# A change to a kernel

A Trainium2 kernel in raw Bass. Each change is traced through the code before it is run; then its result is given, and at the end why.

## The inputs

From the reference program:

~~~python
D_MODEL = 1024
BATCH = 1
SEQ = 512
DEPTH = 1
DEC_BATCH = 8
DEC_SEQ = 8
PAST_LEN = 4096
PAGE_SIZE = 128
PLE_DIM = 256
MIX_WIDTH = D_MODEL
MLSTM_WIDTH = MIX_WIDTH // 2
MLSTM_HEADS = 4
MLSTM_DH = MLSTM_WIDTH // MLSTM_HEADS
MLSTM_CHUNK = 64
POOL_WIDTH = MIX_WIDTH - MLSTM_WIDTH
POOL_WINDOWS = (2, 4, 8, 16)
POOL_GROUPS = len(POOL_WINDOWS)
POOL_GDIM = POOL_WIDTH // POOL_GROUPS
POOL_BUF = max(POOL_WINDOWS) - 1
IN_COLS = 4 * MLSTM_WIDTH + 2 * MLSTM_HEADS + POOL_WIDTH
N_EXPERTS = 64
TOP_K = 8
N_EXPERT_GROUPS = 8
TOPK_GROUPS = 4
EXPERT_FF = 256
SHARED_FF = 256
ROUTED_SCALE = 2.5
MOE_BLOCK = 1024
NORM_EPS = 1e-6
kernel_name = "hymba_mlstm_pool_moe_ple_step"
~~~

The reference program's inputs, by name, type and shape:

~~~text
x_prompt: float32 [1, 512, 1024]
x_sample: float32 [8, 8, 1024]
p_prompt: float32 [1, 1, 512, 256]
p_sample: float32 [1, 8, 8, 256]
state_C: float32 [1, 8, 4, 128, 128]
state_n: float32 [1, 8, 4, 128]
state_m: float32 [1, 8, 4]
state_pool: float32 [1, 8, 15, 512]
norm_mix_g: float32 [1, 1024]
w_in: float32 [1, 1024, 2568]
b_igate: float32 [1, 4]
b_fgate: float32 [1, 4]
head_norm_g: float32 [1, 512]
w_pool: float32 [1, 4, 128, 128]
pool_scale: float32 [1, 512]
w_out: float32 [1, 1024, 1024]
norm_ffn_g: float32 [1, 1024]
router_w: float32 [1, 1024, 64]
router_bias: float32 [1, 64]
ex_w1: float32 [1, 64, 1024, 256]
ex_w3: float32 [1, 64, 1024, 256]
ex_w2: float32 [1, 64, 256, 1024]
sh_w1: float32 [1, 1024, 256]
sh_w3: float32 [1, 1024, 256]
sh_w2: float32 [1, 256, 1024]
norm_ple_g: float32 [1, 1024]
w_ple_gate: float32 [1, 1024, 1024]
w_ple_proj: float32 [1, 256, 1024]
final_norm_g: float32 [1024]
~~~

## The kernel

This version passes the check below. Parts that the changes do not touch are left out, as marked.

~~~python
from contextlib import ExitStack
import concourse.bass as bass
# ... lines 3 to 15 stand in the diff
    g = []
    for i in range(NT):
        g += [(("x1T", i, 0), "v"), (("x1T", i, 1), "s")]
    g += [(("g", 0), "v"), (("g", 1), "v")]
    g += [(("q", j, n), "s") for j in range(H) for n in range(2)]
# ... lines 21 to 44 left out
    g += wo(0) + wo(1) + norm2(0) + wo(2) + shared(0) + norm2(1) + wo(3) + shared(1) + norm2(2)
    g += wo(4) + shared(2) + norm2(3)
    g += [(("pT", i), "s") for i in range(NT)]
    g += shared(3) + norm2(4)
    g += [(("pj", i, n), "s") for i in range(2) for n in range(2)]
# ... lines 50 to 57 stand in the diff
                 norm_ffn_g, router_w, router_bias, ex_w1, ex_w3, ex_w2, sh_w1, sh_w3, sh_w2,
                 norm_ple_g, w_ple_gate, w_ple_proj, final_norm_g,
                 y_prompt, y_sample, C_prompt, n_prompt, m_prompt, pool_prompt,
                 C_sample, n_sample, m_sample, pool_sample):
    _, SEQ, DM = x_prompt.shape
    NB, DS, _ = x_sample.shape
    H = state_C.shape[2]
    NE = ex_w1.shape[1]
    FF = ex_w1.shape[3]
    PLE = p_prompt.shape[3]
    R = state_pool.shape[2]
    NP_ = SEQ // P
    NT = NP_ + 1
    NS = NB * DS
    T = SEQ + NS
    TH = T // 2
    KT = DM // P
    MW = H * P
    DE = P + 1
    ROWS = [P] * NP_ + [NS]
# ... lines 78 to 81 left out
    K = 8
    PASSES = -(-T // P)
    NEX = NE + 2
    assert (SEQ, NS, DM, H, NE, FF, PLE, R) == (512, 64, 1024, 4, 64, 256, 256, 15)
# ... lines 86 to 90 left out
    with ctx:
        def sb(name, shape, dt=F32):
            return ctx.enter_context(nc.sbuf_tensor(name, shape, dt))
        def sem(name):
            return ctx.enter_context(nc.semaphore(name))
# ... lines 96 to 102 stand in the diff
        mixT = mixpj[:, 0:KT * T].rearrange("p (c t) -> p c t", t=T)
        proj = mixpj[:, :].rearrange("p (i n) -> p i n", n=DM)
        ring = sb("ring", [P, 2, KT * 512])
        g_a = sb("g_a", [P, DM])
        g_b = sb("g_b", [P, DM])
        ident = sb("ident", [P, P])
        tri = sb("tri", [P, P])
        before = sb("before", [P, P])
        onesf = sb("onesf", [P, P])
        iotaf = sb("iotaf", [P, P])
        iotap = sb("iotap", [P, P])
        small = sb("small", [P, 32])
        eps_c, neg_half = small[:, 0:1], small[:, 1:2]
        gate_b = small[:, 2:3]
        hn_g = small[:, 4:8]
# ... lines 118 to 123 stand in the diff
        used = {"mixer": 0, "experts": 0}
        def carve(phase, n, at=None):
            if at is None:
                at = used[phase]
                used[phase] += n
                assert used[phase] <= ARENA
            return arena[:, at:at + n], at
        def mx(n):
            return carve("mixer", n)[0]
        def ex(n):
            return carve("experts", n)[0]
# ... lines 135 to 191 left out
        for _ in range(2):
            w13.append(ex(2 * KT * FF).rearrange("p (w c f) -> p w c f", w=2, f=FF))
            w2s.append(ex(2 * DM).rearrange("p (c n) -> p c n", n=DM))
        xg = [ex(DM) for _ in range(2)]
# ... lines 196 to 207 stand in the diff
        rbias = ex(NE)
        rw = arena[:, og_at:og_at + KT * NE].rearrange("p (c e) -> p c e", e=NE)
        p_at = og_at + KT * NE
        ptile = arena[:, p_at:p_at + NT * PLE].rearrange("p (i n) -> p i n", n=PLE)
# ... lines 212 to 227 stand in the diff
        bank = [ctx.enter_context(nc.psum_tensor(f"bank{k}", [P, 512], F32)) for k in range(8)]
        s_x = [sem(f"s_xin{i}") for i in range(NT)]
        s_small = sem("s_small")
        s_ga, s_gb = sem("s_ga"), sem("s_gb")
        s_ring = [sem("s_ring0"), sem("s_ring1")]
        s_wg = sem("s_wg")
        s_state = sem("s_state")
        s_c0 = sem("s_c0")
        s_const = sem("s_const")
        filled = sem("filled")
# ... lines 238 to 243 stand in the diff
        s_dif, s_exp, s_msk, s_pt = sem("s_dif"), sem("s_exp"), sem("s_msk"), sem("s_pt")
        s_difs, s_exps, s_msks, s_vb, s_place = (sem(n) for n in ("s_difs", "s_exps", "s_msks", "s_vb", "s_place"))
        s_sqh, s_var, s_pw, s_ha = sem("s_sqh"), sem("s_var"), sem("s_pw"), sem("s_ha")
        s_stat = sem("s_stat")
        s_sh, s_p, s_rt = sem("s_sh"), sem("s_p"), sem("s_rt")
        s_x1 = sem("s_x1")
        s_silu_sh, s_hsh = sem("s_silu_sh"), sem("s_hsh")
        s_xsd = [sem("s_xsd0"), sem("s_xsd1")]
        s_sel0 = sem("s_sel0")
        s_np = sem("s_np")
        s_carried = sem("s_carried")
        s_w13 = [sem("s_w13a"), sem("s_w13b")]
        s_w2 = [sem("s_w2a"), sem("s_w2b")]
        s_gather = [sem("s_gather0"), sem("s_gather1")]
        s_scatter = [sem("s_scatter0"), sem("s_scatter1")]
        (s_cols, s_onehot, s_index, s_h, s_xgT0, s_out1, s_silu, s_xgT1, s_hT, s_out0,
# ... lines 260 to 267 stand in the diff
        GROUPS = psum_groups(NT, H, KT)
        AT = {key: n for n, (key, _) in enumerate(GROUPS)}
        ORD, seen = {}, {"v": 0, "s": 0}
        for key, e in GROUPS:
            seen[e] += 1
            ORD[key] = (e, seen[e])
        def free_bank(pe, *key):
# ... lines 275 to 278 left out
            return bank[g % 8]
        def full_bank(eng, *key):
            eng.wait_ge(filled, AT[key] + 1)
            return bank[AT[key] % 8]
        def after(eng, *key):
            eng.wait_ge(filled, AT[key] + 1)
        def wait_drained(eng, *key):
            e, n = ORD[key]
            eng.wait_ge(drained[e], n)
        progress = {"v": 0, "s": 0}
        def drain(e, ins, *key):
            progress[e] += 1
            assert ORD[key] == (e, progress[e]), (key, ORD[key], progress[e])
            ins.then_inc(drained[e], 1)
# ... lines 293 to 306 left out
        def _(sp):
            xin = [x_prompt[0, P * i:P * i + P, :] for i in range(NP_)] + [x_sample.rearrange("b t d -> (b t) d")]
            sp.dma_start(x[:, 0, :], xin[0]).then_inc(s_x[0], 16)
            sp.dma_start(g_a[:, :], bc(norm_mix_g[0])).then_inc(s_ga, 16)
            for i in range(1, NT):
                sp.dma_start(x[0:ROWS[i], i, :], xin[i]).then_inc(s_x[i], 16)
            wi = w_in[0].rearrange("(p c) n -> p c n", c=KT)
            sp.wait_ge(s_const, 1)
# ... lines 315 to 347 left out
            sp.dma_start(g_b[:, :], bc(norm_ffn_g[0])).then_inc(s_gb, 16)
# ... lines 349 to 379 left out
            sp.dma_start(rw, router_w[0].rearrange("(p c) e -> p c e", c=KT)).then_inc(s_rt, 16)
            sp.dma_start(rbias, bc(router_bias[0])).then_inc(s_rt, 16)
            def load_expert(j, w1, w3, w2, s13, s2):
                sp.dma_start(w13[j][:, 0], w1.rearrange("(p c) f -> p c f", c=KT)).then_inc(s13, 16)
                sp.dma_start(w13[j][:, 1], w3.rearrange("(p c) f -> p c f", c=KT)).then_inc(s13, 16)
# ... lines 385 to 390 left out
            sp.wait_ge(s_xs, NT)
            sp.dma_start(g_a[:, :], bc(norm_ple_g[0])).then_inc(s_ga, 16)
            for i in range(NT):
                if i == NT - 1:
                    load_chunk("pj")
                sp.wait_ge(s_xs, NT + i + 1)
# ... lines 397 to 402 stand in the diff
            sp.wait_ge(s_np, 1)
            passes = sp.value_load(np_i[0:1, 0:1], min_val=1, max_val=PASSES)
            with sp.Fori(2, passes * NE, 2) as n:
                for j in range(2):
                    e = sp.snap((n + j) % NE)
                    sp.wait_ge(s_mm1, n + j - 1)
                    sp.dma_start(w13[j][:, 0], ex_w1[0, bass.ds(e, 1)].rearrange("a (p c) f -> p (a c) f", c=KT)
                                 ).then_inc(s_w13[j], 16)
                    sp.dma_start(w13[j][:, 1], ex_w3[0, bass.ds(e, 1)].rearrange("a (p c) f -> p (a c) f", c=KT)
                                 ).then_inc(s_w13[j], 16)
# ... lines 413 to 418 stand in the diff
                sp.dma_start(yout[i], og[i % 2][0:ROWS[i], :]).then_inc(s_yo[i % 2], 16)
            sp.wait_ge(s_yo[0], 16 * 3)
            sp.wait_ge(s_yo[1], 16 * 2)
        @block.gpsimd
        def _(pool):
            n_step = [0]
            def link(ins):
                n_step[0] += 1
                ins.then_inc(pool_step, 1)
                pool.wait_ge(pool_step, n_step[0])
            pool.memset(wg, 0.0).then_inc(s_const, 1)
            pool.memset(eps_c, EPS)
            pool.memset(neg_half, -0.5)
# ... lines 432 to 439 left out
            pool.affine_select(out=ident[:, :], in_=ident[:, :], compare_op=ALU.not_equal, fill=1.0, base=0,
                               pattern=[[-1, P]], channel_multiplier=1).then_inc(s_const, 1)
# ... lines 442 to 445 left out
            pool.affine_select(out=tri[:, :], in_=tri[:, :], compare_op=ALU.is_ge, fill=0.0, base=0,
                               pattern=[[1, P]], channel_multiplier=-1)
            pool.affine_select(out=before[:, :], in_=before[:, :], compare_op=ALU.is_ge, fill=0.0, base=-1,
                               pattern=[[1, P]], channel_multiplier=-1)
            pool.affine_select(out=sel4, in_=sel4, compare_op=ALU.not_equal, fill=1.0, base=0,
                               pattern=[[-1, H], [0, P]], channel_multiplier=1)
            link(pool.affine_select(out=bmask[:, 0:NB], in_=bmask[:, 0:NB], compare_op=ALU.is_ge, fill=0.0, base=0,
                                    pattern=[[-DS, NB]], channel_multiplier=1))
            pool.affine_select(out=bmask[:, 0:NB], in_=bmask[:, 0:NB], compare_op=ALU.is_ge, fill=0.0, base=DS - 1,
                               pattern=[[DS, NB]], channel_multiplier=-1)
            bd3 = bd.rearrange("p (b t) -> p b t", t=DS)
            pool.affine_select(out=bd3, in_=tri[0:NS, 0:NS].rearrange("p (b t) -> p b t", t=DS),
# ... lines 458 to 467 stand in the diff
                r = ROWS[i]
                pool.wait_ge(s_sq, count + i + 1)
# ... lines 470 to 475 stand in the diff
                if g == 0:
                    wait_drained(pool, "buf")
                else:
                    pool.wait_ge(s_pooled, g)
                src = uext[:, g, :]
                at = 0
                for k in range(g + 1):
# ... lines 483 to 485 left out
                    ins = pool.tensor_tensor(dst[:, at:EXT], src[:, at:EXT], src[:, at - w:EXT - w], ALU.add)
# ... lines 487 to 499 left out
            pool.tensor_tensor(Ds, Ds, bd.unsqueeze(1).to_broadcast([NS, H, NS]), ALU.mult).then_inc(s_msks, 1)
            for n, (r, i0, i1) in enumerate(((P, 0, NP_), (NS, NP_, NT))):
                pool.wait_ge(s_var, n + 1)
                nh = neg_half[0:r, :].unsqueeze(2).to_broadcast([r, i1 - i0, H])
                pool.tensor_tensor(fac[0:r, 3, i0:i1, :], fac[0:r, 2, i0:i1, :], nh, ALU.pow).then_inc(s_pw, 1)
            wait_drained(pool, "haT", NT - 1)
            pool.wait_ge(s_stat, 16 * STORES)
# ... lines 507 to 528 stand in the diff
                pool.wait_ge(s_index, base + n)
                wait_on_its_own()
                pool.indirect_dma_start(xg[b], None, xs_dram,
                                        bass.IndirectOffsetOnAxis(slot[k][:, 0:1], 0),
                                        bounds_check=T - 1, oob_is_err=False).then_inc(s_gather[b], 16)
            pool.wait_ge(s_np, 1)
            passes = pool.value_load(np_i[0:1, 0:1], min_val=1, max_val=PASSES)
            with pool.Fori(0, passes, 1) as r:
                gather(r * NEX, 1, 0, 0)
                gather(r * NEX, 2, 1, 1)
                with pool.Fori(0, NE, 4) as n:
                    for j in range(4):
                        pool.wait_ge(s_pxt, r * (NE + 1) + n + (j + 1))
# ... lines 542 to 569 stand in the diff
                r = ROWS[i]
                act.activation(junk[0:r, :], x[0:r, i, :], ACT.Square, accum_out=ss[0:r, i:i + 1]).then_inc(s_sq, 1)
                act.wait_ge(s_sq, n)
            for i in range(NT + 1):
                if i < NT:
                    act.wait_ge(s_x[i], 16)
                    square(i, i + 1)
                if i >= 1:
                    b = full_bank(act, "x1T", i - 1, 1)
                    r = ROWS[i - 1]
                    drain("s", act.copy(xT[:, 4:8, tok(i - 1)], b[:, :].rearrange("p (c t) -> p c t", t=P)[:, :, 0:r]),
# ... lines 581 to 585 left out
            for j in range(H):
                for n in range(2):
                    b = full_bank(act, "q", j, n)
                    drain("s", act.mul(qT[:, j, TH * n:TH * n + TH], b[:, 0:TH], float(P) ** -0.5), "q", j, n)
# ... lines 590 to 592 left out
            for j in range(H):
                for n in range(2):
                    b = full_bank(act, "k", j, n)
                    drain("s", act.copy(kT[:, j, TH * n:TH * n + TH], b[:, 0:TH]), "k", j, n)
            act.wait_ge(s_small, 16 * 5)
            for j in range(H):
                for n in range(2):
                    b = full_bank(act, "mix", j, n)
                    drain("s", act.activation(mixT[:, H + j, TH * n:TH * n + TH], b[:, 0:TH], ACT.Copy,
                                              scale=pl_s[:, j:j + 1]), "mix", j, n)
            b = full_bank(act, "pp")
            drain("s", act.copy(ppo, b[0:R, :]), "pp")
            b = full_bank(act, "ps")
            drain("s", act.copy(pso, b[0:NS, :]), "ps")
            for h in range(H):
# ... lines 608 to 612 left out
                drain("s", act.activation(so[:, h, :], b[:, :], ACT.Tanh, scale=0.5), "o", h)
                for i in range(NP_):
                    b = full_bank(act, "num", h, i)
                    drain("s", act.copy(nb[:, i, h, :], b[:, 0:DE]), "num", h, i)
# ... lines 617 to 624 left out
            for h in range(H):
                b = full_bank(act, "Cp", h)
                drain("s", act.copy(Cp[:, h, :], b[:, 0:DE]), "Cp", h)
            b = full_bank(act, "kns")
            drain("s", act.copy(kws, b[0:NS, :].rearrange("p (h d) -> p h d", d=P)), "kns")
            b = full_bank(act, "o", 4)
            drain("s", act.activation(so[0:NS, 4, :], b[0:NS, :], ACT.Tanh, scale=0.5), "o", 4)
            b = full_bank(act, "nT")
            drain("s", act.copy(numT, b[:, 0:H * NS].rearrange("p (h t) -> p h t", t=NS)), "nT")
            b = full_bank(act, "nTt")
            drain("s", act.copy(nb[0:NS, NP_, :, 0:P], b[0:NS, :].rearrange("p (h d) -> p h d", d=P)), "nTt")
            wait_drained(act, "nTt")
            for h in range(H):
                ins = act.activation(junk[0:NS, 0:P], nb[0:NS, NP_, h, 0:P], ACT.Square,
                                     accum_out=fac[0:NS, 0, NP_, h:h + 1])
# ... lines 640 to 643 left out
            drain("s", act.copy(nout[0:H, P:2 * P], b[0:H, P:2 * P]), "nout")
# ... lines 645 to 647 left out
            def x2t(i):
                r = ROWS[i]
                b = full_bank(act, "x2T", i, 1)
                drain("s", act.copy(xT[:, 4:8, tok(i)], b[:, :].rearrange("p (c t) -> p c t", t=P)[:, :, 0:r]),
                      "x2T", i, 1)
                b = full_bank(act, "r", i)
                drain("s", act.activation(sc_[0:r, i, :], b[0:r, 0:NE], ACT.Tanh, scale=0.5), "r", i)
# ... lines 655 to 658 left out
            def sht(i):
                r = ROWS[i]
                b = full_bank(act, "shT", i)
                drain("s", act.copy(hT[:, :, 0:r], b[:, 0:2 * P].rearrange("p (c t) -> p c t", t=P)[:, :, 0:r]),
# ... lines 663 to 677 left out
            for i in range(NT):
                b = full_bank(act, "pT", i)
                r = ROWS[i]
                drain("s", act.copy(pT[:, :, tok(i)], b[:, 0:2 * P].rearrange("p (c t) -> p c t", t=P)[:, :, 0:r]),
# ... lines 682 to 684 left out
            def pj(i):
                r = ROWS[i]
                for n in range(2):
                    b = full_bank(act, "pj", i, n)
                    drain("s", act.copy(proj[0:r, i, 512 * n:512 * n + 512], b[0:r, :]), "pj", i, n)
# ... lines 690 to 694 left out
            def xg_half(base, n, b):
                act.wait_ge(s_pxt, base + n)
                act.copy(xgT[b][:, 4:8, :], bank[1][:, :].rearrange("p (c t) -> p c t", t=P)).then_inc(s_xgT1, 1)
            act.wait_ge(s_np, 1)
            passes = act.value_load(np_i[0:1, 0:1], min_val=1, max_val=PASSES)
            with act.Fori(0, passes, 1) as r:
                xg_half(r * (NE + 1), 1, 0)
                with act.Fori(0, NE, 4) as n:
                    for j in range(4):
# ... lines 704 to 706 left out
                        act.activation(hs, bank[2][:, 0:FF], ACT.Silu).then_inc(s_silu, 1)
                        xg_half(r * (NE + 1) + n, j + 2, 1 - b)
                        act.wait_ge(s_pht, blk)
                        act.copy(hT, bank[4][:, 0:2 * P].rearrange("p (c t) -> p c t", t=P)).then_inc(s_hT, 1)
                        act.wait_ge(s_mm2, blk)
# ... lines 712 to 733 stand in the diff
            def link(ins):
                n_step[0] += 1
                ins.then_inc(dve_step, 1)
                dve.wait_ge(dve_step, n_step[0])
            def swizzled(row, r):
                return row[0:r, :].rearrange("t (c p) -> t p c", p=P)
            def normalise(i, dst, g, count):
                r = ROWS[i]
                dve.wait_ge(s_rstd, count + i + 1)
                dve.scalar_tensor_tensor(out=swizzled(dst, r), in0=x[0:r, i, :].rearrange("t (p c) -> t p c", c=KT),
                                         scalar=rstd[0:r, i:i + 1],
                                         in1=g[0:r, :].rearrange("t (p c) -> t p c", c=KT),
                                         op0=ALU.mult, op1=ALU.mult).then_inc(s_xs, 1)
            def turned(key, i):
                b = full_bank(dve, key, i, 0)
                r = ROWS[i]
                drain("v", dve.tensor_copy(xT[:, 0:4, tok(i)],
# ... lines 751 to 760 left out
            for n in range(2):
# ... lines 762 to 764 left out
                drain("v", dve.tensor_scalar(r_f[:, c], b[32:32 + H, 0:TH], gate_b[32:32 + H, :], None, ALU.add),
# ... lines 766 to 771 left out
            dve.wait_ge(s_const, 3)
# ... lines 773 to 788 left out
            dve.wait_ge(s_const, 3)
            for j in range(H):
                for n in range(2):
# ... lines 792 to 799 left out
                    drain("v", ins, "u", j, n)
# ... lines 801 to 804 left out
            drain("v", ins, "buf")
# ... lines 806 to 824 left out
            for i in range(NT):
                b = full_bank(dve, "v", i)
                r = ROWS[i]
                drain("v", dve.tensor_copy(v[0:r, i, :, 0:P], b[0:r, :].rearrange("p (h d) -> p h d", d=P)), "v", i)
# ... lines 829 to 833 left out
            drain("v", dve.tensor_copy(anat[0:NS, :, NP_, :], nat[0:NS, :, NP_, :]), "nat")
# ... lines 835 to 837 left out
            for h in range(H):
# ... lines 839 to 842 left out
                for j in range(NP_):
                    dve.tensor_scalar(D[:, BLK[j]:BLK[j + 1]], b[:, P * j:SEQ], anat[:, 0, j, h:h + 1], 0.0,
                                      ALU.subtract, ALU.max).then_inc(s_dif, 1)
                dve.wait_ge(s_dif, NP_ * h + NP_)
                drain("v", dve.memset(small[0:1, 30:31], 0.0), "Mb", h)
                if h:
                    after(dve, "num", h - 1, NP_ - 1)
                for j in range(NP_):
                    b = full_bank(dve, "S", h, j)
                    dve.wait_ge(s_msk, NP_ * h + j + 1)
                    drain("v", dve.tensor_tensor(PT[:, BLK[j]:BLK[j + 1]], b[:, 0:SEQ - P * j],
                                                 D[:, BLK[j]:BLK[j + 1]], ALU.mult), "S", h, j)
                wait_drained(dve, "S", h, NP_ - 1)
                dve.memset(small[0:1, 30:31], 0.0).then_inc(s_pt, NP_)
            def factors(n, r, i0, i1):
# ... lines 858 to 865 left out
                dve.tensor_scalar(f[2], f[2], 1.0 / P, EPS, ALU.mult, ALU.add).then_inc(s_var, 1)
                dve.wait_ge(s_pw, n + 1)
                link(dve.scalar_tensor_tensor(out=f[5], in0=f[3], scalar=0.5, in1=f[1], op0=ALU.mult, op1=ALU.mult))
            for k in range(2):
# ... lines 870 to 875 left out
                drain("v", dve.tensor_copy(fwb[:, hh2, :], ms[:, :, 2 * NS:2 * NS + NB]), "Ms", k)
# ... lines 877 to 880 left out
            drain("v", dve.tensor_tensor(PTs, b[0:NS, 0:H * NS].rearrange("p (h t) -> p h t", t=NS), Ds, ALU.mult), "Ss")
            for h in range(H):
# ... lines 883 to 885 left out
                drain("v", dve.tensor_tensor(kw[:, h % 2], b[:, :].rearrange("p (j d) -> p j d", d=P),
# ... lines 887 to 891 left out
            drain("v", dve.tensor_copy(C0[:, :, :, P], b[:, 0:NB * H].rearrange("p (b h) -> p b h", h=H)), "n0")
# ... lines 893 to 895 left out
            drain("v", ins, "nqs")
            wait_drained(dve, "nqs")
            link(dve.tensor_reduce(nb[0:NS, NP_, :, P], nq9, AX.X, ALU.add))
            for h in range(H):
# ... lines 900 to 904 left out
                for c in range(3):
# ... lines 906 to 911 left out
                    drain("v", ins, "C", h, c)
            wait_drained(dve, "nTt")
            factors(1, NS, NP_, NT)
            def turn_ha(i):
                b = full_bank(dve, "haT", i)
                r = ROWS[i]
                drain("v", dve.tensor_tensor(
# ... lines 919 to 935 left out
            def add_x(key, i):
                r = ROWS[i]
                for n in range(2):
                    b = full_bank(dve, key, i, n)
                    c = slice(512 * n, 512 * n + 512)
                    drain("v", dve.tensor_tensor(x[0:r, i, c], b[0:r, :], x[0:r, i, c], ALU.add), key, i, n)
                wait_drained(dve, key, i, 1)
            def x1(i):
                add_x("wo", i)
                dve.memset(small[0:1, 30:31], 0.0).then_inc(s_x1, 1)
# ... lines 946 to 950 left out
            def x2t(i):
# ... lines 952 to 957 left out
                drain("v", dve.tensor_tensor(hh[0:r, :], b[0:r, FF:2 * FF], hs[0:r, :], ALU.mult), "sh", i)
                wait_drained(dve, "sh", i)
                dve.memset(small[0:1, 30:31], 0.0).then_inc(s_hsh, 1)
# ... lines 961 to 1002 left out
            dve.wait_ge(s_const, 4)
# ... lines 1004 to 1019 left out
            link(dve.tensor_tensor(by_group(t1_), by_group(t1_), spread(g4[6]), ALU.add))
            for i in range(NT):
                dve.max(top[:, i, :], t1_[:, i, :])
            link(dve.memset(small[0:1, 30:31], 0.0))
            for i in range(NT):
                dve.match_replace(out=t2_[:, i, :], in_to_replace=top[:, i, :], in_values=t1_[:, i, :],
                                  imm_value=2 * NEG)
            link(dve.memset(small[0:1, 30:31], 0.0))
            link(dve.tensor_tensor(sel_, t1_, t2_, ALU.not_equal))
            link(dve.tensor_tensor(gt_, sc_, sel_, ALU.mult))
            link(dve.tensor_reduce(g4[7][:, :, 0], gt_, AX.X, ALU.add))
            link(dve.reciprocal(g4[7][:, :, 1], g4[7][:, :, 0]))
            link(dve.memset(sel_[NS:P, NP_, :], 0.0))
# ... lines 1033 to 1084 stand in the diff
                one_hot(r * NEX, 2, 1, 1)
                index(r * NEX, 1, 0)
                index(r * NEX, 2, 1)
                xg_half(r * (NE + 1), 1, 0)
                with dve.Fori(0, NE, 4) as n:
                    for j in range(4):
                        b = j % 2
                        blk = r * NE + n + (j + 1)
                        one_hot(r * NEX + n, j + 3, b, n + (j + 2))
                        dve.wait_ge(s_silu, blk)
                        dve.scalar_tensor_tensor(out=hh, in0=bank[2][:, FF:2 * FF], scalar=gate[j][:, 0:1], in1=hs,
# ... lines 1096 to 1098 left out
                        dve.wait_ge(s_mm2, blk)
                        dve.wait_ge(s_scatter[b], r * (NE // 2 * 16) + n * 8 + (j // 2 + 1) * 16)
                        dve.tensor_copy(og[b][:, 512:DM], bank[6][:, :]).then_inc(s_out1, 1)
                dve.wait_ge(s_onehot, r * NEX + NEX)
                dve.tensor_scalar(iotap[:, :], iotap[:, :], float(P), None, ALU.add).then_inc(s_place, 1)
# ... lines 1104 to 1107 left out
            def embed(i):
                r = ROWS[i]
                wait_drained(dve, "gt", i, 1)
                g = gsig[i % 2][0:r, :]
                link(dve.scalar_tensor_tensor(out=g, in0=g, scalar=1.0, in1=proj[0:r, i, :],
# ... lines 1113 to 1140 stand in the diff
                r = ROWS[i]
                for n in range(2):
                    b = free_bank(pe, key, i, n)
                    for c in range(4):
                        s = (4 * n + c) * P
                        ins = pe.transpose(b[:, P * c:P * c + r], src[0:r, s:s + P], ident[0:r, 0:r])
                    ins.then_inc(filled, 1)
# ... lines 1148 to 1151 left out
            pe.wait_ge(s_const, 2)
            for i in range(NT):
                pe.wait_ge(s_xs, i + 1)
# ... lines 1155 to 1162 left out
            for name in ("q", "k", "u"):
                chunk_in(pe, name)
                w = chunk(name).rearrange("p (c n) -> p c n", n=512)
                for j in range(H):
                    for n in range(2):
                        b = free_bank(pe, name, j, n)
                        reduce_over(b[:, 0:TH], lambda c: w[:, c, P * j:P * j + P],
                                    lambda c: xT[:, c, TH * n:TH * n + TH], KT).then_inc(filled, 1)
# ... lines 1171 to 1296 left out
            def norm2(i):
                r = ROWS[i]
                pe.wait_ge(s_xs, NT + i + 1)
# ... lines 1300 to 1303 left out
                reduce_over(b[0:r, 0:NE], lambda c: xT[:, c, tok(i)], lambda c: rw[:, c, :], KT).then_inc(filled, 1)
# ... lines 1305 to 1358 left out
            b = free_bank(pe, "pos")
            for i in range(NT + 1):
                for k in range(min(i + 1, NT)):
                    ins = pe.matmul(b[:, NE * i:NE * i + NE], before[:, :] if k == i else onesf[:, :], sel_[:, k, :],
                                    start=(k == 0), stop=(k == min(i, NT - 1)))
# ... lines 1364 to 1372 stand in the diff
                pe.wait_ge(s_gather[b], gathers)
                for c in range(8):
                    ins = pe.transpose(bank[c // 4][:, P * (c % 4):P * (c % 4) + P], xg[b][:, P * c:P * c + P],
                                       ident[:, :])
                ins.then_inc(s_pxt, 1)
            wait_drained(pe, "pos")
            wait_drained(pe, "pj", NT - 1, 1)
            pe.wait_ge(s_np, 1)
            passes = pe.value_load(np_i[0:1, 0:1], min_val=1, max_val=PASSES)
            with pe.Fori(0, passes, 1) as r:
                pick(r * NEX, 1, 0)
                pe.wait_ge(s_index, r * NEX + 1)
                pick(r * NEX, 2, 1)
                turn_rows(r * HG + 16, 0)
                with pe.Fori(0, NE, 4) as n:
                    for j in range(4):
# ... lines 1389 to 1402 left out
                        pe.wait_ge(s_index, r * NEX + n + (j + 2))
                        pick(r * NEX + n, j + 3, b)
                        pe.wait_ge(s_hT, blk)
                        pe.wait_ge(s_w2[b], r * (NE // 2 * 16) + n * 8 + (j // 2 + 1) * 16)
                        for half in range(2):
                            for c in range(2):
                                ins = pe.matmul(bank[5 + half][:, :], hT[:, c, :],
                                                w2s[b][:, c, 512 * half:512 * half + 512], start=(c == 0),
                                                stop=(c == 1))
                        ins.then_inc(s_mm2, 1)
            pe.wait_ge(s_out0, passes * NE)
            pe.wait_ge(s_out1, passes * NE)
# ... lines 1415 to 1424 stand in the diff
                    chunk_in(pe, f"gt{n}")
                    b = free_bank(pe, "gt", i, n)
                    w = chunk(f"gt{n}").rearrange("p (c n) -> p c n", n=512)
                    reduce_over(b[0:r, :], lambda c: xT[:, c, tok(i)], lambda c: w[:, c, :], KT
# ... lines 1429 to 1458 left out
~~~

## The check

Each version is built for the chip and then run in the instruction-level simulator with its race detector on. The run must end, and the outputs must be finite and agree with the reference within bounds. A version can fail by a data race, a semaphore race, a deadlock, NaN or inf, wrong values, a read of memory that it has not written, or a refusal by the build. The simulator fills memory that was never written with NaN and refuses most reads of bytes that still belong to an earlier tile.

## Change 1, to the kernel above

~~~diff
--- before.py
+++ after.py
@@ -3,13 +3,14 @@
 from concourse import mybir
 F32 = mybir.dt.float32
 I32 = mybir.dt.int32
+BF16 = mybir.dt.bfloat16
 ALU = mybir.AluOpType
 ACT = mybir.ActivationFunctionType
 AX = mybir.AxisListType
 P = 128
 EPS = 1e-6
 NEG = -1e30
-FAR = 100000
+FAR = 1 << 14
 ROUTED_SCALE = 2.5
 WINDOWS = (2, 4, 8, 16)
 def psum_groups(NT, H, KH):
@@ -50,8 +51,11 @@
     g += shared(4)
     g += [(("pj", i, n), "s") for i in range(2, NT) for n in range(2)]
     g += [(("pos",), "v")]
-    for i in range(NT):
-        g += [(("x3T", i, 0), "v"), (("x3T", i, 1), "s"), (("gt", i, 0), "s"), (("gt", i, 1), "s")]
+    for i in range(NT + 1):
+        if i < NT:
+            g += [(("x3T", i, 0), "v"), (("x3T", i, 1), "s")]
+        if i:
+            g += [(("gt", i - 1, 0), "s"), (("gt", i - 1, 1), "s")]
     return g
 def decoder_step(nc, x_prompt, x_sample, p_prompt, p_sample, state_C, state_n, state_m, state_pool,
                  norm_mix_g, w_in, b_igate, b_fgate, head_norm_g, w_pool, pool_scale, w_out,
@@ -96,7 +100,7 @@
         def tok(i):
             return slice(P * i, P * i + ROWS[i])
         xs_dram = nc.dram_tensor("xs_dram", [T, DM], F32).ap()
-        ex_dram = nc.dram_tensor("ex_dram", [T * K, DM], F32).ap()
+        y_dram = nc.dram_tensor("y_dram", [T + P, DM], F32).ap()
         x = sb("x", [P, NT, DM])
         xT = sb("xT", [P, KT, T])
         mixpj = sb("mixpj", [P, NT * DM])
@@ -118,6 +122,8 @@
         pl_s = small[:, 8:12]
         ss = sb("ss", [P, NT])
         rstd = sb("rstd", [P, NT])
+        ssf = sb("ssf", [P, NT])
+        rstdf = sb("rstdf", [P, NT])
         junk = sb("junk", [P, DM])
         ARENA = 25503
         arena = sb("arena", [P, ARENA])
@@ -196,12 +202,15 @@
         xgT = [ex(DM).rearrange("p (c t) -> p c t", t=P) for _ in range(2)]
         og_at = used["experts"]
         og = [ex(DM) for _ in range(2)]
-        onehot = [ex(NT * P).rearrange("p (i t) -> p i t", t=P) for _ in range(2)]
+        onehot = [ex(NT * P // 2).bitcast(BF16).rearrange("p (i t) -> p i t", t=P) for _ in range(2)]
+        ex(KT * NE + NT * PLE + 2 * T - 2 * DM - NT * P)
         hs = ex(FF)
         hh = ex(FF)
         hT = ex(2 * P).rearrange("p (c t) -> p c t", t=P)
         NC = 4 * NT
         table = ex((NEX + 3) * NC).rearrange("p (e c) -> p e c", c=NC)
+        tplace = table[:, :, 0:NT]
+        tpick = table[:, :, NT:NC].bitcast(BF16).rearrange("p e (i c) -> p e i c", c=6)
         cols = [ex(NC) for _ in range(2)]
         sc_, bi_, t1_, t2_, sel_, gt_ = (ex(NT * NE).rearrange("p (i e) -> p i e", e=NE) for _ in range(6))
         gs_ = ex(8 * NT * NG).rearrange("p (k i g) -> p k i g", i=NT, g=NG)
@@ -212,16 +221,17 @@
         pT = arena[:, p_at + NT * PLE:p_at + NT * PLE + 2 * T].rearrange("p (c t) -> p c t", t=T)
         lower = ex(NG * NG).rearrange("p (a b) -> p a b", b=NG)
         top = ex(NT * K).rearrange("p (i k) -> p i k", k=K)
-        keys = ex(NT * K).rearrange("p (i k) -> p i k", k=K)
+        place5 = [c[:, 0:NT] for c in cols]
+        pick6 = [c[:, NT:NC].bitcast(BF16).rearrange("p (i c) -> p i c", i=NT) for c in cols]
         xs2 = xg
         xs3 = [a.rearrange("p c t -> p (c t)") for a in xgT]
-        cg = [arena[:, k * DM:(k + 1) * DM] for k in range(K)]
-        gsig = [arena[:, (K + k) * DM:(K + k + 1) * DM] for k in range(2)]
-        tokf = sb("tokf", [P, NT])
-        toki = sb("toki", [P, NT], I32)
-        ebase = sb("ebase", [P, NE])
-        keyi = sb("keyi", [P, NT, K], I32)
-        slot = [sb(f"slot{k}", [P, 2], I32) for k in range(4)]
+        gsig = [arena[:, k * DM:(k + 1) * DM] for k in range(2)]
+        partf = sb("partf", [P, NT])
+        tilef = sb("tilef", [P, NT])
+        toki = sb("toki", [P, 2 * NT], I32)
+        binf = sb("binf", [P, 1])
+        token = [sb(f"token{k}", [P, 1]) for k in range(2)]
+        slot = [sb(f"slot{k}", [P, 1], I32) for k in range(4)]
         gate = [sb(f"gate{k}", [P, 1]) for k in range(4)]
         np_f = sb("np_f", [1, 4])
         np_i = sb("np_i", [1, 1], I32)
@@ -238,6 +248,7 @@
         drained = {"v": sem("drained_v"), "s": sem("drained_s")}
         s_sq = sem("s_sq")
         s_rstd = sem("s_rstd")
+        s_sqf, s_rstdf = sem("s_sqf"), sem("s_rstdf")
         s_xs = sem("s_xs")
         s_abs, s_ln, s_mrow, s_em = sem("s_abs"), sem("s_ln"), sem("s_mrow"), sem("s_em")
         s_wsum, s_pooled = sem("s_wsum"), sem("s_pooled")
@@ -260,8 +271,8 @@
          s_psel, s_pxt, s_mm1, s_pht, s_mm2) = (sem(n) for n in (
              "s_cols", "s_onehot", "s_index", "s_h", "s_xgT0", "s_out1", "s_silu", "s_xgT1", "s_hT", "s_out0",
              "s_psel", "s_pxt", "s_mm1", "s_pht", "s_mm2"))
-        s_cg = [sem(f"s_cg{k}") for k in range(K)]
-        s_x2 = sem("s_x2")
+        s_ydram = sem("s_ydram")
+        s_token = sem("s_token")
         s_x3, s_y = sem("s_x3"), sem("s_y")
         s_yo = [sem("s_yo0"), sem("s_yo1")]
         dve_step, act_step, pool_step = sem("dve_step"), sem("act_step"), sem("pool_step")
@@ -397,6 +408,9 @@
                 sp.dma_start(xs_dram[P * i:P * i + ROWS[i], :], xs2[i % 2][0:ROWS[i], :]).then_inc(s_xsd[i % 2], 16)
             sp.dma_start(g_b[:, :], bc(final_norm_g)).then_inc(s_gb, 16)
             load_chunk("gt0")
+            for i in range(NT):
+                wait_drained(sp, "y", i, 1)
+                sp.dma_start(y_dram[P * i:P * i + ROWS[i], :], x[0:ROWS[i], i, :]).then_inc(s_ydram, 16)
             after(sp, "y", NT - 1, 1)
             load_expert(1, ex_w1[0, 1], ex_w3[0, 1], ex_w2[0, 1], s_w13[1], s_w2[1])
             load_chunk("gt1")
@@ -413,6 +427,10 @@
                     sp.wait_ge(s_mm2, n + j - 1)
                     sp.dma_start(w2s[j], ex_w2[0, bass.ds(e, 1)].rearrange("a (c p) n -> p (a c) n", p=P)
                                  ).then_inc(s_w2[j], 16)
+            for b in range(2):
+                sp.wait_ge(s_scatter[b], passes * (NE // 2 * 16) + 16)
+            for i in range(NT):
+                sp.dma_start(x[0:ROWS[i], i, :], y_dram[P * i:P * i + ROWS[i], :]).then_inc(s_x[i], 16)
             yout = [y_prompt[0, P * i:P * i + P, :] for i in range(NP_)] + [y_sample.rearrange("b t d -> (b t) d")]
             for i in range(NT):
                 sp.wait_ge(s_y, i + 1)
@@ -458,10 +476,13 @@
                                compare_op=ALU.is_ge, fill=0.0, base=0, pattern=[[-DS, NB], [0, DS]],
                                channel_multiplier=1)
             pool.iota(rcnt_i, pattern=[[0, H], [1, 16]], base=1, channel_multiplier=0)
-            pool.iota(toki[:, :], pattern=[[P, NT]], base=-FAR, channel_multiplier=1)
+            pool.iota(toki[:, 0:NT], pattern=[[0, NT]], base=0, channel_multiplier=1)
+            pool.iota(toki[:, NT:2 * NT], pattern=[[P, NT]], base=-FAR, channel_multiplier=0)
             link(pool.iota(iotai, pattern=[[1, P]], base=0, channel_multiplier=0))
             pool.tensor_copy(rcnt, rcnt_i)
-            pool.tensor_copy(tokf[:, :], toki[:, :])
+            pool.tensor_copy(tilef[:, :], toki[:, NT:2 * NT])
+            link(pool.tensor_copy(partf[:, :], toki[:, 0:NT]))
+            pool.tensor_scalar(binf[:, :], partf[:, 0:1], float(T), None, ALU.add)
             link(pool.tensor_copy(iotaf[:, :], iotai))
             pool.tensor_copy(iotap[:, :], iotaf[:, :]).then_inc(s_const, 1)
             def rms(i, count):
@@ -470,6 +491,12 @@
                 link(pool.tensor_scalar(ss[0:r, i:i + 1], ss[0:r, i:i + 1], 1.0 / DM, EPS, ALU.mult, ALU.add))
                 pool.tensor_tensor(rstd[0:r, i:i + 1], ss[0:r, i:i + 1], neg_half[0:r, :], ALU.pow
                                    ).then_inc(s_rstd, 1)
+            def final_rms(i):
+                r = ROWS[i]
+                pool.wait_ge(s_sqf, i + 1)
+                link(pool.tensor_scalar(ssf[0:r, i:i + 1], ssf[0:r, i:i + 1], 1.0 / DM, EPS, ALU.mult, ALU.add))
+                pool.tensor_tensor(rstdf[0:r, i:i + 1], ssf[0:r, i:i + 1], neg_half[0:r, :], ALU.pow
+                                   ).then_inc(s_rstdf, 1)
             for i in range(NT):
                 rms(i, 0)
             for g in range(H):
@@ -507,22 +534,24 @@
             link(pool.memset(lower, 1.0))
             pool.affine_select(out=lower, in_=lower, compare_op=ALU.is_ge, fill=0.0, base=-1,
                                pattern=[[1, NG], [-1, NG]], channel_multiplier=0)
-            link(pool.memset(table[:, NE:NEX + 3, :], 0.0))
-            pool.memset(table[:, NE:NEX + 3, 0:NT], -1.0).then_inc(s_const, 1)
+            link(pool.memset(table[:, :, :], 0.0))
+            pool.memset(tplace[:, NE:NEX + 3, :], -1.0)
+            pool.tensor_copy(tpick[:, :, :, 0], partf[:, :].unsqueeze(1).to_broadcast([P, NEX + 3, NT]))
+            pool.tensor_copy(tpick[:, :, :, 1], tilef[:, :].unsqueeze(1).to_broadcast([P, NEX + 3, NT])
+                             ).then_inc(s_const, 1)
             for i in range(NT):
                 rms(i, NT)
             for k in range(2):
                 pool.wait_ge(s_xsd[k], 16 * (3 - k))
             after(pool, "x2T", NT - 1, 1)
             pool.memset(xg[0], 0.0)
-            for k in (2, 3):
-                pool.memset(slot[k][:, :], FAR)
             link(pool.memset(xg[1], 0.0))
             for b in range(2):
-                pool.indirect_dma_start(ex_dram, bass.IndirectOffsetOnAxis(slot[2 + b][:, 1:2], 0), xg[b], None,
-                                        bounds_check=T * K - 1, oob_is_err=False).then_inc(s_scatter[b], 16)
+                pool.dma_start(y_dram[T + P // 2 * b:T + P // 2 * (b + 1), :], xg[b][0:P // 2, :]
+                               ).then_inc(s_scatter[b], 16)
             for b in range(2):
                 pool.wait_ge(s_scatter[b], 16)
+            pool.wait_ge(s_ydram, 16 * NT)
             def wait_on_its_own():
                 pool.sem_inc(s_carried, 1)
             def gather(base, n, k, b):
@@ -542,28 +571,17 @@
                         gather(r * NEX + n, j + 3, (j + 2) % 4, j % 2)
                         pool.wait_ge(s_out0, r * NE + n + (j + 1))
                         pool.wait_ge(s_out1, r * NE + n + (j + 1))
+                        pool.wait_ge(s_scatter[1 - j % 2], r * (NE // 2 * 16) + n * 8 + (1 + (j + 1) // 2) * 16)
                         wait_on_its_own()
-                        pool.indirect_dma_start(ex_dram, bass.IndirectOffsetOnAxis(slot[j][:, 1:2], 0),
-                                                og[j % 2], None, bounds_check=T * K - 1,
-                                                oob_is_err=False).then_inc(s_scatter[j % 2], 16)
+                        pool.indirect_dma_start(y_dram, bass.IndirectOffsetOnAxis(slot[j][:, 0:1], 0),
+                                                og[j % 2], None, compute_op=ALU.add).then_inc(s_scatter[j % 2], 16)
                 pool.wait_ge(s_pxt, (r + 1) * (NE + 1))
-            for b in range(2):
-                pool.wait_ge(s_scatter[b], passes * (NE // 2 * 16) + 16)
-            pool.wait_ge(s_mm2, passes * NE)
-            wait_on_its_own()
-            for i in range(NT):
-                for k in range(K):
-                    if i:
-                        pool.wait_ge(s_x2, K * (i - 1) + k + 1)
-                    r = ROWS[i]
-                    pool.indirect_dma_start(cg[k][0:r, :], None, ex_dram,
-                                            bass.IndirectOffsetOnAxis(keyi[0:r, i, k:k + 1], 0),
-                                            bounds_check=T * K - 1, oob_is_err=False).then_inc(s_cg[k], 16)
-                if i:
-                    rms(i - 1, 2 * NT)
-            rms(NT - 1, 2 * NT)
-            for i in range(NT):
-                rms(i, 3 * NT)
+            for i in range(4):
+                rms(i, 2 * NT)
+            final_rms(0)
+            rms(4, 2 * NT)
+            for i in range(1, NT):
+                final_rms(i)
         @block.scalar
         def _(act):
             def square(i, n):
@@ -712,22 +730,37 @@
                         act.wait_ge(s_scatter[b], r * (NE // 2 * 16) + n * 8 + (j // 2 + 1) * 16)
                         act.copy(og[b][:, 0:512], bank[5][:, :]).then_inc(s_out0, 1)
                 act.wait_ge(s_xgT1, (r + 1) * (NE + 1))
-            for i in range(NT):
-                r = ROWS[i]
-                act.wait_ge(s_x2, K * (i + 1))
+            def square3(i):
+                act.wait_ge(s_x[i], 32)
                 square(i, 2 * NT + i + 1)
-                b = full_bank(act, "x3T", i, 1)
-                drain("s", act.copy(xT[:, 4:8, tok(i)], b[:, :].rearrange("p (c t) -> p c t", t=P)[:, :, 0:r]),
-                      "x3T", i, 1)
+            def final_square(i):
+                r = ROWS[i]
+                act.wait_ge(s_x3, i + 1)
+                act.activation(junk[0:r, :], x[0:r, i, :], ACT.Square, accum_out=ssf[0:r, i:i + 1]).then_inc(s_sqf, 1)
+                act.wait_ge(s_sqf, i + 1)
+            def gates(i):
+                r = ROWS[i]
                 for n in range(2):
                     b = full_bank(act, "gt", i, n)
                     if i >= 2 and n == 0:
                         act.wait_ge(s_x3, i - 1)
                     drain("s", act.activation(gsig[i % 2][0:r, 512 * n:512 * n + 512], b[0:r, :], ACT.Tanh,
                                               scale=0.5), "gt", i, n)
-            for i in range(NT):
-                act.wait_ge(s_x3, i + 1)
-                square(i, 3 * NT + i + 1)
+            square3(0)
+            for i in range(NT):
+                r = ROWS[i]
+                if i + 1 < NT:
+                    square3(i + 1)
+                b = full_bank(act, "x3T", i, 1)
+                drain("s", act.copy(xT[:, 4:8, tok(i)], b[:, :].rearrange("p (c t) -> p c t", t=P)[:, :, 0:r]),
+                      "x3T", i, 1)
+                if i:
+                    gates(i - 1)
+                if i >= 2:
+                    final_square(i - 2)
+            gates(NT - 1)
+            final_square(NT - 2)
+            final_square(NT - 1)
         @block.vector
         def _(dve):
             n_step = [0]
@@ -1033,52 +1066,43 @@
             dve.memset(small[0:1, 30:31], 0.0).then_inc(s_sel0, 1)
             link(dve.tensor_tensor(gt_, gt_, g4[7][:, :, 1:2].to_broadcast([P, NT, NE]), ALU.mult))
             add_x("y", 4)
-            tb4 = table[:, 0:NE, :].rearrange("p e (c i) -> p c i e", i=NT)
-            dve.tensor_scalar(tb4[:, 3], gt_, ROUTED_SCALE, None, ALU.mult)
-            dve.tensor_copy(tb4[:, 1], tokf[:, :].unsqueeze(2).to_broadcast([P, NT, NE]))
+            link(dve.tensor_scalar(gt_, gt_, ROUTED_SCALE, None, ALU.mult))
+            for k in range(3):
+                part = tpick[:, 0:NE, :, 2 + k].rearrange("p e i -> p i e")
+                link(dve.tensor_copy(part, gt_))
+                if k < 2:
+                    link(dve.tensor_tensor(gt_, gt_, part, ALU.subtract))
             b = full_bank(dve, "pos")
             pos = b[:, 0:NT * NE].rearrange("p (i e) -> p i e", e=NE)
-            counts = b[:, NT * NE:(NT + 1) * NE]
-            link(dve.tensor_tensor_scan(ebase[:, :], onesf[:, 0:NE], counts, 0.0, ALU.mult, ALU.add))
-            link(dve.scalar_tensor_tensor(out=ebase[:, :], in0=ebase[:, :], scalar=-float(FAR), in1=counts,
-                                          op0=ALU.add, op1=ALU.subtract))
-            dve.tensor_tensor(t2_, pos, ebase[:, :].unsqueeze(1).to_broadcast([P, NT, NE]), ALU.add)
             dve.tensor_scalar(t1_, pos, 1.0, None, ALU.add)
             drain("v", dve.tensor_reduce(np_f[0:1, 0:1], b[0:1, NT * NE:(NT + 1) * NE], AX.X, ALU.max), "pos")
             wait_drained(dve, "pos")
-            dve.tensor_copy(tb4[:, 2], t2_)
             link(dve.tensor_tensor(t1_, t1_, sel_, ALU.mult))
-            link(dve.tensor_scalar(tb4[:, 0], t1_, -1.0, None, ALU.add))
+            link(dve.tensor_scalar(tplace[:, 0:NE, :].rearrange("p e i -> p i e"), t1_, -1.0, None, ALU.add))
             link(dve.tensor_scalar(np_f[0:1, 1:2], np_f[0:1, 0:1], P + 0.5, 1.0, ALU.is_gt, ALU.add))
             for k in range(2, PASSES):
                 link(dve.tensor_scalar(np_f[0:1, 2:3], np_f[0:1, 0:1], k * P + 0.5, None, ALU.is_gt))
                 link(dve.tensor_tensor(np_f[0:1, 1:2], np_f[0:1, 1:2], np_f[0:1, 2:3], ALU.add))
             dve.tensor_copy(np_i[0:1, 0:1], np_f[0:1, 1:2]).then_inc(s_np, 1)
-            link(dve.scalar_tensor_tensor(out=t2_.rearrange("p i e -> p (i e)"), in0=t2_.rearrange("p i e -> p (i e)"),
-                                          scalar=float(FAR + 1), in1=sel_.rearrange("p i e -> p (i e)"),
-                                          op0=ALU.add, op1=ALU.mult))
-            for i in range(NT):
-                dve.max(keys[:, i, :], t2_[:, i, :])
-            link(dve.memset(small[0:1, 30:31], 0.0))
-            link(dve.tensor_scalar(keyi[:, :, :], keys, -1.0, None, ALU.add))
             def one_hot(base, n, b, e):
                 dve.tensor_copy(cols[b], table[:, bass.ds(e, 1), :].rearrange("p a c -> p (a c)")
                                 ).then_inc(s_cols, 1)
                 dve.wait_ge(s_cols, base + n)
                 for i in range(NT):
-                    ins = dve.tensor_scalar(onehot[b][:, i, :], iotap[:, :], cols[b][:, i:i + 1], None, ALU.is_equal)
+                    ins = dve.tensor_scalar(onehot[b][:, i, :], iotap[:, :], place5[b][:, i:i + 1], None, ALU.is_equal)
                 ins.then_inc(s_onehot, 1)
             def index(base, n, k):
                 dve.wait_ge(s_psel, base + n)
-                dve.tensor_copy(gate[k][:, :], bank[7][:, 2:3])
-                dve.tensor_scalar(slot[k][:, :], bank[7][:, 0:2], float(FAR), None, ALU.add).then_inc(s_index, 1)
+                dve.tensor_reduce(token[k % 2][:, :], bank[7][:, 0:2], AX.X, ALU.add).then_inc(s_token, 1)
+                dve.tensor_reduce(gate[k][:, :], bank[7][:, 2:5], AX.X, ALU.add)
+                dve.wait_ge(s_token, base + n)
+                dve.tensor_scalar(slot[k][:, :], token[k % 2][:, :], float(FAR), binf[:, :], ALU.add, ALU.min
+                                  ).then_inc(s_index, 1)
             def xg_half(base, n, b):
                 dve.wait_ge(s_pxt, base + n)
                 dve.tensor_copy(xgT[b][:, 0:4, :], bank[0][:, :].rearrange("p (c t) -> p c t", t=P)
                                 ).then_inc(s_xgT0, 1)
             dve.wait_ge(s_np, 1)
-            for b in range(2):
-                dve.wait_ge(s_scatter[b], 16)
             passes = dve.value_load(np_i[0:1, 0:1], min_val=1, max_val=PASSES)
             with dve.Fori(0, passes, 1) as r:
                 one_hot(r * NEX, 1, 0, 0)
@@ -1113,28 +1137,29 @@
                                               op0=ALU.add, op1=ALU.mult))
                 dve.scalar_tensor_tensor(out=x[0:r, i, :], in0=g, scalar=0.5, in1=x[0:r, i, :],
                                          op0=ALU.mult, op1=ALU.add).then_inc(s_x3, 1)
+            def final(i):
+                r = ROWS[i]
+                dve.wait_ge(s_rstdf, i + 1)
+                if i >= 2:
+                    dve.wait_ge(s_yo[i % 2], 16 * (i // 2))
+                dve.scalar_tensor_tensor(out=og[i % 2][0:r, :], in0=x[0:r, i, :], scalar=rstdf[0:r, i:i + 1],
+                                         in1=g_b[0:r, :], op0=ALU.mult, op1=ALU.mult).then_inc(s_y, 1)
             dve.wait_ge(s_ga, 32)
             dve.wait_ge(s_gb, 32)
-            for i in range(NT):
-                r = ROWS[i]
-                for k in range(K):
-                    dve.wait_ge(s_cg[k], 16 * (i + 1))
-                    dve.tensor_tensor(x[0:r, i, :], x[0:r, i, :], cg[k][0:r, :], ALU.add).then_inc(s_x2, 1)
-                    dve.wait_ge(s_x2, K * i + k + 1)
-                if i >= 2:
-                    after(dve, "x3T", i - 2, 1)
-                normalise(i, xs3[i % 2], g_a, 2 * NT)
+            normalise(0, xs3[0], g_a, 2 * NT)
+            for i in range(NT):
+                if i + 1 < NT:
+                    if i:
+                        after(dve, "x3T", i - 1, 1)
+                    normalise(i + 1, xs3[(i + 1) % 2], g_a, 2 * NT)
                 turned("x3T", i)
                 if i:
                     embed(i - 1)
+                if i >= 2:
+                    final(i - 2)
             embed(NT - 1)
-            for i in range(NT):
-                r = ROWS[i]
-                dve.wait_ge(s_rstd, 3 * NT + i + 1)
-                if i >= 2:
-                    dve.wait_ge(s_yo[i % 2], 16 * (i // 2))
-                dve.scalar_tensor_tensor(out=og[i % 2][0:r, :], in0=x[0:r, i, :], scalar=rstd[0:r, i:i + 1],
-                                         in1=g_b[0:r, :], op0=ALU.mult, op1=ALU.mult).then_inc(s_y, 1)
+            final(NT - 2)
+            final(NT - 1)
         @block.tensor
         def _(pe):
             def turn(key, i, src):
@@ -1364,9 +1389,8 @@
             ins.then_inc(filled, 1)
             def pick(base, n, b):
                 pe.wait_ge(s_onehot, base + n)
-                c = cols[b].rearrange("p (c i) -> p c i", i=NT)
                 for i in range(NT):
-                    ins = pe.matmul(bank[7][:, 0:3], onehot[b][:, i, :], c[:, 1:4, i], start=(i == 0),
+                    ins = pe.matmul(bank[7][:, 0:5], onehot[b][:, i, :], pick6[b][:, i, 0:5], start=(i == 0),
                                     stop=(i == NT - 1))
                 ins.then_inc(s_psel, 1)
             def turn_rows(gathers, b):
@@ -1415,10 +1439,14 @@
             pe.wait_ge(s_xgT0, passes * (NE + 1))
             pe.wait_ge(s_xgT1, passes * (NE + 1))
             pe.wait_ge(s_index, passes * NEX)
-            for i in range(NT):
-                r = ROWS[i]
-                pe.wait_ge(s_xs, 2 * NT + i + 1)
-                turn("x3T", i, xs3[i % 2])
+            for i in range(NT + 1):
+                if i < NT:
+                    pe.wait_ge(s_xs, 2 * NT + i + 1)
+                    turn("x3T", i, xs3[i % 2])
+                if i == 0:
+                    continue
+                i -= 1
+                r = ROWS[i]
                 wait_drained(pe, "x3T", i, 0)
                 wait_drained(pe, "x3T", i, 1)
                 for n in range(2):
~~~

### Trace

1. Hunks in order.
- FAR becomes 16384; BF16 is named.
- `psum_groups` puts the x3T groups one tile ahead of gt.
- `y_dram` [704, 1024] replaces `ex_dram`; `ssf` and `rstdf` are new.
- onehot becomes bf16, with a padding `ex`. Table and cols split into `place5` (fp32) and `pick6` (bf16). keys, cg, ebase and keyi go; partf, tilef, binf and token arrive; slot is [P,1].
- Semaphores `s_sqf`, `s_rstdf`, `s_ydram`, `s_token` arrive; `s_cg`, `s_x2` go.
- SP stores x to `y_dram`, and loads it back after the experts.
- Pool: iotas, full table fill, zeroing of dummy rows, accumulating scatter, reordered rms.
- ACT, DVE, PE: new table contents, `index`, `pick`, and a skewed final phase.

2. Arena. rw, ptile and pT span 512+1280+1152 = 2944 words from `og_at`. Now og is 2048, the onehots 2·320 = 640, and the padding 512+1280+1152−2048−640 = 256: total 2944. So hs starts exactly where pT ends. Could onehot overwrite pT early? DVE writes it after "pos" is filled, which PE issues after the pj groups that read pT. Space shrinks. Closed.

3. Earlier table write. Pool now fills all 69 rows, not five, after `wait_drained(pool, "haT", NT - 1)` and `s_stat, 16 * STORES`. haT is the last mixer result drained by VectorE before wo, which reads mixT outside the arena, and all state stores are complete. The mixer layout is left out, but nothing printed reads a mixer carve later. DVE writes columns 2–4 and tplace after `dve.wait_ge(s_const, 4)`, whose fourth increment sits on the last Pool copy. The first memset is linked; the later writes are disjoint from each other.

4. Encoding. NC is 20: 5 places, then 15 words = 30 bf16 = 5×6. tilef is 128·(i−128), i from 0 to 4: −16384 … −15872, eight significant bits, exact in bf16; partf 0..127 is exact too. Gate splits into three bf16 parts, each copy and subtraction linked. Copying cols as fp32 moves pairs as bits: word (4,5) has a zero upper half, so part 3 is a subnormal fp32. If a copy flushed it, the first two parts still carry about 16 bits of gate. The upper halves are finite, so no NaN pattern arises. Column 5 is zeroed by the memset. Closed within tolerance.

5. `pick`: bf16 stationary [128,128] and bf16 moving [128,5] into bank 7 fp32, 5 columns. Products with one-hot values are exact. `index` reduces 0:2 into token, increments s_token, reduces 2:5 into gate, waits for token, then forms `min(token + 16384, 576 + p)`. Each reduce has one PSUM input and an fp32 output. For token 130: 2 + (128−16384) + 16384 = 130. An empty row gives 16384, clipped to 576+p, at most 703, inside 704 rows. Gather checks against 575 and skips it. Calls per pass are NE+2 = NEX, so `base + n` matches s_token. Within a pass, PE's next pick waits s_index, set by the slot instruction behind both reduces on strict-FIFO VectorE, as the Trainium skill describes that queue.

6. Who writes the operands? binf and partf: Pool, with the third s_const increment (iotap) after them, and DVE waits 3. slot: index. The removed memsets of slot 2 and 3 served only the old dummy scatter, as did DVE's removed wait for 16. Pool itself still waits 16 on both before the loop.

7. Accumulation. The Trainium skill's DMA page warns that repeated destinations within one DMA lose additions, and that overlapping accumulates must wait for each other. Tokens within one expert are distinct; dummies are distinct by partition. Between DMAs: `s_scatter[1 - j % 2]` with n=0: j=0 needs 16 on [1] (zero fill); j=1 needs 32 on [0] (expert 0); j=2 needs 32 on [1] (expert 1); j=3 needs 48 on [0] (expert 2). At n=4, j=0: 32+16 = 48 on [1], expert 3. At n=60, j=3: 480+48 = 528 = 16+32·16 on [0], expert 62. Pass 2 adds 512. Every scatter waits for its predecessor. The DMA is issued from Pool, which the same page requires for accumulation. Whether slot rewrites wait for the scatter two blocks earlier rests on lines left out and is not altered.

8. `y_dram` initial contents. SP waits `drained` for (y,i,1), after both halves of x are added, and stores. Pool waits 80 on s_ydram before any scatter. Cycle? DVE reaches add_x("y",4) after s_const 4 and rms, both before Pool's wait. The next SP expert load comes later than y anyway. No cycle.

9. Load back. SP waits passes·512+16 on both parities, so all scatters landed; s_x[i] goes 16 to 32 and ACT waits 32. The stores of x completed before Pool's scatters, so the overwrite is ordered.

10. Final phase deadlock test. ACT: sq0, sq1, x3T0; sq2, x3T1, gt0; sq3, x3T2, gt1, fin0; sq4, x3T3, gt2, fin1; x3T4, gt3, fin2; gt4, fin3, fin4. Pool: rms0–3, fin0, rms4, fin1–4. Suspicion: does Pool's fin0 block rms4 needed by ACT's fin0? fin0 needs embed0, which DVE runs at i=1 after normalise2 and turned1, using rms0–2 and gt0 only. ACT's x3T2 and gt1 need normalise2, PE and x3T1 drains. DVE final0 at i=2 follows embed1, released by gt1; ACT fin0 and Pool fin0 then release it. normalise4 at i=3 follows rms4, since ACT sq4 precedes x3T3. At the end gt4 waits s_x3 ≥ 3 (embed2 done at i=3), embed4 follows, fin4 needs 5. No cycle.

11. PSUM order. PE fills x3T0; x3T1, gt0; …; gt4, equal to the new list; ACT's drains have the same order, so the assertions hold.

12. Reuse. normalise(i+1) waits x3T i−1 second half filled, freeing xs3. gates(2) waits s_x3 ≥ 1 for gsig[0]. gsig now lies on w13[0], last read by matmuls ahead of gt on PE. xs3 overlies xgT: ACT's last xgT write precedes its square on the same queue, which reaches DVE through s_sq and s_rstd. og is rewritten by final after scatters (through s_x) and, for i ≥ 2, after s_yo. ssf and rstdf have their own semaphores, so s_sq and s_rstd stay single-order counts.

13. Weighing. No fault follows from the printed lines. The riskiest new access is the accumulating scatter into shared rows; `pool.wait_ge(s_scatter[1 - j % 2], ...)` with the s_ydram wait closes it. Remaining doubt lies in the bitcast views, the early fill of the whole table over an unseen mixer layout, and builder rules. A pass is forecast.

Verdict before the run: it passes the check (chance of passing: 81 in 100).

### Result

The version passed the check.

## Why change 1 passed

A near version failed with a data race:

~~~text
RaceCondition: Single-core race (core 0)
WRITE(arena) without proper synchronization with prior op READ(arena) which is DVE instruction #232, but this WRITE is only synchronized with DVE instructions through #231.
Prior Instruction I-1554 : DVE TensorTensor wait:S[filled]>=157 out=[dt.float32@arena_set+19328:[[25503, 128], [1, 256]]] in=[dt.float32@bank2_set+256:[[512, 128], [1, 256]], dt.float32@arena_set+19072:[[25503, 128], [1, 256]]] op=AluOpType.mult  update:S[drained_v]++1
Current Instruction I-889 : ACT TensorCopy wait:S[filled]>=166 out=[dt.float32@arena_set+18432:[[25503, 128], [576, 2], [1, 128]]] in=[dt.float32@bank5_set:[[512, 128], [1, 256]]]  update:S[drained_s]++1
~~~

From that version to this one:

~~~diff
--- before.py
+++ after.py
@@ -204,4 +204,5 @@
         og = [ex(DM) for _ in range(2)]
         onehot = [ex(NT * P // 2).bitcast(BF16).rearrange("p (i t) -> p i t", t=P) for _ in range(2)]
+        ex(KT * NE + NT * PLE + 2 * T - 2 * DM - NT * P)
         hs = ex(FF)
         hh = ex(FF)
~~~

The easiest place to break is the shared space after `og_at`, because `pT` is an alias carved by hand there. The experts' carves ahead of `og_at` sum to 8192 + 4096 + 2048 + 2048 = 16384 words. From there `rw`, `ptile` and `pT` take 512 + 1280 + 1152 = 2944, so `pT` covers words 18176 to 19327. `og` and the halved `onehot` take only 2048 + 640 = 2688.

The line that keeps it right is `ex(KT * NE + NT * PLE + 2 * T - 2 * DM - NT * P)`. It adds 256 words, so `hs` starts at 19328, just past `pT`.

The near version lacks that line, and `hs` starts at 19072. Its message fits: I-1554 reads 256 words at 19072 (`hs`) and writes 19328 (`hh`). I-889, ACT's `pT` copy for tile 2 (18432 = 18176 + 256), writes a second run of 19008 to 19135, overlapping words 19072 to 19135. ACT waits on `filled` from PE, which does not cover DVE's read of `hs` for the "sh" product of tile 3.

Before the change, fp32 `onehot` took 1280 words, which put `hs` 384 words beyond `pT`. The rule, from the code and the message: overlapping carves need an ordering between their users.

On a chip. No chip run of this version is shown, and a pass in the simulator leaves that open.

The trace in hindsight. The forecast was right. Step 2 decided it: "So hs starts exactly where pT ends" recounts to 16384 + 2944 = 19328, with padding 256. It asked only whether `onehot` could hit `pT`; the near run shows that `hs` was the carve at risk, and the same sum closes it. Step 13 ranked the accumulating scatter as riskiest; its waits recount (528 on [0] for the last block of pass one, 512 more per pass). Step 3 rested on an unseen mixer layout, step 7 partly on left-out lines. The pass settles, for the simulator, the early table fill, the bitcast views and the builder's rules.

To carry over. When a buffer in a shared arena shrinks, recompute where every later carve starts against hand-placed aliases such as `pT`, and check whether their users on different engines are ordered.
